# A change to a kernel

A Trainium2 kernel in raw Bass. Each change is traced through the code before it is run; then its result is given, and at the end why.

## The inputs

From the reference program:

~~~python
D_MODEL = 1024
BATCH = 1
SEQ = 512
DEPTH = 2
N_MIXERS = 2
EXPAND = 2
D_INNER = EXPAND * D_MODEL
EPS = 1e-6
GLA_HEADS = 4
GLA_KEY_DIM = D_MODEL // 2
GLA_DK = GLA_KEY_DIM // GLA_HEADS
GLA_DV = D_INNER // GLA_HEADS
GLA_GATE_RANK = 16
GLA_GATE_TAU = 16.0
GLA_CHUNK = 64
GLA_IN = 2 * GLA_KEY_DIM + 2 * D_INNER + GLA_GATE_RANK
S5_GROUP = 16
S5_GROUPS = D_INNER // S5_GROUP
S5_STATE = 64
S5_DT_MIN = 1e-3
S5_DT_MAX = 1e-1
S5_IN = 2 * D_INNER
N_GLA = (DEPTH + 1) // 2
N_S5 = DEPTH // 2
DEPTH_2 = 1
N_META = 16
ROPE_THETA = 10000.0
BLOCK_Q = 128
MLA_HEADS = 8
MLA_Q_RANK = 256
MLA_KV_RANK = 128
MLA_NOPE_DIM = 64
MLA_ROPE_DIM = 32
MLA_QK_DIM = MLA_NOPE_DIM + MLA_ROPE_DIM
MLA_V_DIM = 64
DSA_HEADS = 8
DSA_HEAD_DIM = 64
IDX_HEADS = 8
IDX_DIM = 64
TOPK_MAX = 256
MIX_WIDTH = MLA_HEADS * MLA_V_DIM + DSA_HEADS * DSA_HEAD_DIM
C_IN = sum(IN_SIZES)
D_FF_RAW = -(-8 * D_MODEL // 3)
D_FF = -(-D_FF_RAW // 256) * 256
_drawn_inputs = setup_inputs
def setup_inputs(seed=0):
    out = dict(first_inputs(seed))
    for name, value in second_inputs(seed + 1).items():
        if name != "x":
            out[name + "_2"] = value
    return out
def setup_inputs(seed=0):
    import zlib
    import numpy as np
    out = dict(_drawn_inputs(seed))
    spreads = {}
    factors = {'gla_norm': 3.199,
     'gla_head_gain': 5.782,
     's5_norm': 8.0,
     's5_lam_re': 8.0,
     's5_log_dt': 2.708,
     's5_b_re': 3.427,
     's5_b_im': 3.424,
     's5_c_re': 3.442,
     's5_c_im': 3.415,
     's5_b_glu': 8.0,
     'final_norm': 3.691,
     'attn_norm_g_2': 3.568,
     'mla_q_norm_g_2': 8.0,
     'mla_kv_norm_g_2': 8.0,
     'ffn_norm_g_2': 3.735,
     'final_norm_g_2': 2.783}
    for name, (base, spread) in spreads.items():
        noise = np.random.default_rng([zlib.crc32(name.encode()), seed]).standard_normal(out[name].shape)
        drawn = base * np.exp(spread * noise) if base else spread * noise
        out[name] = __import__('jax').numpy.asarray(drawn.astype(out[name].dtype))
    for name, factor in factors.items():
        out[name] = (out[name] * factor).astype(out[name].dtype)
    return out
~~~

## The kernel

This version passes the check below. Parts that the changes do not touch are left out, as marked.

~~~python
import math
from contextlib import ExitStack
import numpy as np
import concourse.bass as bass
from concourse import mybir
F32 = mybir.dt.float32
I32 = mybir.dt.int32
U32 = mybir.dt.uint32
F32R = mybir.dt.float32r
ALU = mybir.AluOpType
ACT = mybir.ActivationFunctionType
AX_X = mybir.AxisListType.X
P = 128
T = 512
D = 1024
KD = D // P
# ... lines 17 to 19 left out
KI = DI // P
G_Q, G_K, G_V, G_Z, G_R = 0, 512, 1024, 3072, 5120
NPAIR = T // P
# ... lines 23 to 33 left out
BESIDE = [DENSE[3 * b:3 * b + 3] for b in range(9)] + [DENSE[27:]]
# ... lines 35 to 38 left out
T2 = T + NM
HALF = T2 // 2
TPAD = 640
# ... lines 42 to 84 left out
    for width, rows, oc, os, op in ((DHD, range(P), R_C, R_S, R_P), (MROPE, range(P), R_MC, R_MS, R_MP)):
# ... lines 86 to 96 left out
        self.t, self.loads, self.slot = t, loads, t % 2
class Plan:
    def __init__(self):
        self.loads, self.tiles, self.last_use, self.value = [], {}, [], []
# ... lines 101 to 117 left out
def build(nc, a, out):
# ... lines 119 to 163 left out
    for stage, m in S5_LAST:
        s5_tile(stage, m)
    S5_LOAD = s5_load["s5_u", 0]
    S5_END = S5_LOAD + KI + KD
# ... lines 168 to 181 left out
    plan.tile("ckv", ld)
# ... lines 183 to 189 left out
    for _ in range(2):
        plan.tile("uqr", ld)
    for _ in range(MH // 2):
# ... lines 193 to 195 left out
    for _ in range(MH // 2):
        plan.tile("ukn", ld)
    for _ in range(3):
# ... lines 199 to 202 left out
        plan.tile("ffn_up", ld)
    for m in range(KD):
        plan.tile("ffn_down", *[plan.load((wdn[:, 11 * j:11 * j + 11, m * P:(m + 1) * P], 0, (11, P))) for j in range(2)])
    tiles = plan.tiles
# ... lines 207 to 213 left out
    SPLITS, VALS, split_at, val_at = {}, {}, 0, 0
    for name, k, counted in (("gla", KD, 0), ("o", KI, 1), ("s5", KD, 0), ("g", KI, 0), ("z", KI, 1),
                             ("attn", KD, 0), ("cq", 2, 1), ("ckv", 1, 1), ("oa", KD, 0), ("ffn", KD, 0), ("h", KF, 0)):
        SPLITS[name] = (split_at, k)
# ... lines 218 to 227 left out
    with ExitStack() as ctx:
# ... lines 229 to 245 left out
        ring_lo, _ = place("ring_lo", [P, NSLOT, SLOT], ring_off, F32R)
# ... lines 247 to 256 left out
        ssq = keep("ssq", [P, T2])
# ... lines 258 to 265 left out
        HTh, _ = place("HTh", [P, KD, T], lo, F32R)
        HTl, _ = place("HTl", [P, KD, T], lo + 16 * K1, F32R)
        QG, _ = place("QG", [P, GH, T], lo + 32 * K1)
        KG, _ = place("KG", [P, GH, T], lo + 40 * K1)
        LA, _ = place("LA", [P, GH, T], lo + 48 * K1)
        ATT = LA
        KE, _ = place("KE", [P, NPAIR, GH * GDK], lo + 56 * K1)
        V, _ = place("V", [P, NPAIR, DI], lo + 64 * K1)
        xtok, _ = place("xtok", [P, NPAIR, D], lo + 64 * K1)
# ... lines 275 to 282 left out
        S, _ = place("S", [P, 3, GH * GDV], lo + 96 * K1)
        O, _ = place("O", [P, NPAIR, KI, P], lo + 64 * K1)
        Ol, _ = place("Ol", [P, NPAIR, KI, P], lo + 64 * K1, F32R)
        Oh, _ = place("Oh", [P, KI, T], lo + 96 * K1, F32R)
        SZ, _ = place("SZ", [P, 2, T], lo + 32 * K1)
        hsum, _ = place("hsum", [P, GH, T], lo + 40 * K1)
        gmask, o = place("gmask", [P, T], lo + 128 * K1)
        dec, _ = place("dec", [P, GH, NCH], o)
# ... lines 291 to 298 left out
        r8f8, _ = place("r8f8", [P, 2, P], pvr_off)
# ... lines 300 to 326 left out
        rs5, _ = place("rs5", [P, T], lo + 124 * K1)
        M_tmp, o = place("M_tmp", [P, BG, NB1], lo + 126 * K1)
        GS, _ = place("GS", [P, BG, P], o)
        YB = sq[:, 0, 0:T]
        SZ5 = [rs1[:, 0:T], ssq[:, 0:T]]
        Z, _ = place("Z", [P, KI, T], lo + 16 * K1)
        Zl = [place("Zl0", [P, KI // 2, T], lo + 64 * K1, F32R)[0], place("Zl1", [P, KI // 2, T], lo, F32R)[0]]
        Ul, _ = place("Ul", [P, KI, T], lo + 64 * K1, F32R)
        Uh, _ = place("Uh", [P, KI - GA, T], lo + 96 * K1, F32R)
        UAh, _ = place("UAh", [P, GA, T], lo, F32R)
        UAl, _ = place("UAl", [P, GA, T], lo + 48 * K1, F32R)
        ygate, _ = place("ygate", [P, T], lo + 128 * K1)
# ... lines 339 to 353 left out
        OAh, _ = place("OAh", [P, KD, T], u2_lo, F32R)
# ... lines 355 to 366 left out
        CK, _ = place("CK", [P, T2], att_lo)
# ... lines 368 to 376 left out
        QR, _ = place("QR", [P, 2, T], oa_lo)
# ... lines 378 to 380 left out
        CKh, o = place("CKh", [P, TPAD], o, F32R)
        CKl, o = place("CKl", [P, TPAD], o, F32R)
        ro, o = place("ro", [P, 2, T2], o)
        OA, o = place("OA", [P, KD, T], oa_lo)
        OAl, _ = place("OAl", [P, KD, T], oa_lo, F32R)
        PT2, o = place("PT2", [P, 2, TPAD], o)
        U3h, _ = place("U3h", [P, KD, T], lo, F32R)
        U3l, o = place("U3l", [P, KD, T], att_lo, F32R)
        HF, _ = place("HF", [P, KF, T], o)
# ... lines 390 to 394 left out
        FO, _ = place("FO", [P, KD, T], lo)
        OT, _ = place("OT", [P, NPAIR, D], att_lo)
        PS = ctx.enter_context(nc.psum_tensor("PS", [P, 4, 512], F32))
# ... lines 398 to 401 left out
        tile_done = sem("tile_done")
# ... lines 403 to 409 left out
        val_ready, xhi_ready, xlo_ready = sem("val_ready"), sem("xhi_ready"), sem("xlo_ready")
# ... lines 411 to 448 left out
        pT_ps, pT_sb, pv_out_ps, oa_ready = sem("pT_ps"), sem("pT_sb"), sem("pv_out_ps"), sem("oa_ready")
# ... lines 450 to 457 left out
        def scores(m, head):
            n = keys(PAIRS[m][1])
# ... lines 460 to 462 left out
        def split(ap, i):
            n = keys(i)
            return ap.rearrange("p (h n) -> p h n", h=1 if n <= 512 else 2)
        ROTATIONS = [(QI[:, j, :], 0, P, NM, R_C, tiles["qi"][j]) for j in range(4)]
# ... lines 467 to 477 left out
        PAIRS = []
        for i in range(NPAIR):
            for kind in ("dsa", "mla") if i == 0 else ("mla", "dsa"):
                PAIRS += [(kind, i, hp) for hp in range(4)]
        FIRST_MLA = PAIRS.index(("mla", 0, 0))
        XT_PAIR = len(PAIRS) - KD - 1
# ... lines 484 to 496 left out
        def parts_view(n, shape, at=0):
            return slot_view(n, shape, at, ring_hi), slot_view(n, shape, at, ring_lo)
        def both(pair, *index):
            return tuple(x[index] for x in pair)
        WIDE = [name for name in NORMS if NORMS[name][2] >= 4]
        def summed(name, i):
            return sum(NORMS[other][2] - 1 for other in WIDE[:WIDE.index(name)]) + max(i, 1)
        def token_tiles(width):
            return [(j, min(P, width - j * P)) for j in range((width + P - 1) // P)]
        CK_PARTS = {"cq": (0, T, lambda: PS[:, 1, 0:T]), "ckv": (4, T2, lambda: scale_rows(T2))}
# ... lines 507 to 532 left out
        def norm_applied(eng, name):
            if name == "ck":
                eng.wait_ge(xlo_ready, sum(SPLITS["ckv"]))
            elif name in SPLITS:
                eng.wait_ge(xlo_ready, sum(SPLITS[name]))
# ... lines 538 to 543 left out
        def pe_program(pe):
            def weights_in(n):
                low_parts(pe, n)
            def open_tile(tile):
                weights_in(tile.loads[0])
                if tile.t >= 2:
                    pe.wait_ge(slot_free[tile.slot], tile.t // 2)
            def product(dst, w, x, start, stop):
                pe.matmul(dst, w[0], x[0], start=start, stop=False)
                pe.matmul(dst, w[0], x[1], start=False, stop=False)
                return pe.matmul(dst, w[1], x[0], start=False, stop=stop)
            def feature_tile(tile, weights, rhs, nk, width=T, rows=P, split=None, beside=None):
                open_tile(tile)
                for k in range(nk):
                    if split:
                        pe.wait_ge(xlo_ready, SPLITS[split][0] + k + 1)
                    w, x = weights(k), rhs(k)
                    if width == T:
                        m = product(PS[0:rows, 2 * tile.slot, 0:T], w, x, k == 0, k == nk - 1)
                    else:
                        for h in range(2):
                            m = product(PS[0:rows, 2 * tile.slot + h, 0:HALF], w, tuple(y[:, h * HALF:(h + 1) * HALF] for y in x),
                                        k == 0, k == nk - 1)
                    if k == nk - 1:
# ... lines 568 to 586 stand in the diff
                        w = parts_view(tile.loads[0], (KD, 2 * P))
                        feature_tile(tile, lambda k: both(w, slice(None), k, slice((i % 2) * P, (i % 2 + 1) * P)), rhs, KD, width,
                                     beside=beside and (lambda k: beside(i, k)))
                    if then and (i > 0 or not first):
                        for done_i in (0, 1) if first and i == 1 else (i,):
                            then(done_i)
            def single_stage(stage, rhs, split=None):
                for i, tile in enumerate(tiles[stage]):
                    w = parts_view(tile.loads[0], (KI, P))
                    feature_tile(tile, lambda k: both(w, slice(None), k), rhs, KI, split=split if i == 0 else None)
# ... lines 597 to 599 left out
            def token_stage(stage, x, ntiles, then=None):
                for i, tile in enumerate(tiles[stage]):
                    first = 2 * (i % ((ntiles + 1) // 2))
                    count = min(2, ntiles - first)
                    for j in range(2):
                        open_tile(tile) if j == 0 else weights_in(tile.loads[1])
                        w = parts_view(tile.loads[j], (4, T))
                        for b in range(count):
                            for k in range(4):
                                m = product(PS[:, 2 * tile.slot + b, :], x(4 * j + k, first + b), both(w, slice(None), k),
# ... lines 610 to 612 left out
                        else:
                            m.then_inc(tile_done, 1)
                        if then:
                            then(i, j)
            def norm_sums(name, width):
# ... lines 618 to 621 left out
                for j, w in token_tiles(width):
                    m = pe.matmul(PA[0:w, 3, j:j + 1], ssq[:, j * P:j * P + w], con[:, C_ONE:C_ONE + 1], start=True, stop=True)
# ... lines 624 to 645 left out
            first = tiles["gla_q"][:2]
            wh, wl = parts_view(first[0].loads[0], (KD, 2 * P))
            pe.wait_ge(whi_ready, 1)
            pe.wait_ge(xT_even, 2)
            for k in range(KD):
                pe.wait_ge(xlo_ready, SPLITS["gla"][0] + k + 1)
                for i, tile in enumerate(first):
# ... lines 653 to 655 left out
            weights_in(first[0].loads[0])
            for i, tile in enumerate(first):
                for k in range(KD):
                    m = pe.matmul(PS[:, 2 * tile.slot, 0:T], wl[:, k, i * P:(i + 1) * P], HTh[:, k, :], start=False, stop=k == KD - 1)
                m.then_inc(tile_done, 1)
            for i, tile in enumerate(tiles["gla_q"][2:]):
                w = parts_view(tile.loads[0], (KD, 2 * P))
                feature_tile(tile, lambda k: both(w, slice(None), k, slice(i * P, (i + 1) * P)), lambda k: both(HTp, slice(None), k), KD)
            norm_sums("gla", T)
            pair_stage("gla_k", lambda k: both(HTp, slice(None), k), then=lambda i: norm_rows("gla", T) if i == 0 else None)
            w = parts_view(tiles["gla_r"][0].loads[0], (KD, P))
            feature_tile(tiles["gla_r"][0], lambda k: both(w, slice(None), k), lambda k: both(HTp, slice(None), k), KD)
# ... lines 668 to 671 left out
            token_stage("gla_v", lambda k, b: both(HTp, slice(None), k, slice(b * P, (b + 1) * P)), NPAIR)
# ... lines 673 to 736 left out
            pair_stage("gla_z", lambda k: both(HTp, slice(None), k), then=lambda i: head_rows() if i == 0 else None,
                       beside=lambda i, k: head_sums() if i == 0 and k == 4 else None)
            single_stage("gla_out", lambda k: (Oh[:, k, :], Ol[:, :, k, :]), split="o")
            pe.wait_ge(pt_sb, 2)
            def dense(stage, m, k0, k1):
                tile = tiles[stage][m]
                if k0 == 0:
                    open_tile(tile)
                w = parts_view(tile.loads[0], (KD, 2 * P))
                for k in range(k0, k1):
                    if stage == "glu_a" and m == 0:
                        pe.wait_ge(xlo_ready, SPLITS["g"][0] + k + 1)
                    if stage == "s5_u" and m == 0:
                        pe.wait_ge(xlo_ready, SPLITS["s5"][0] + k + 1)
# ... lines 751 to 753 left out
                if k1 == KD:
                    ins.then_inc(tile_done, 1)
# ... lines 756 to 821 left out
            for b in range(NBATCH):
                beside = BESIDE[b]
# ... lines 824 to 847 left out
            for i, tile in enumerate(tiles["s5_glu"]):
                w = parts_view(tile.loads[0], (KD, 2 * P))
                if i == 0:
                    pe.wait_ge(xlo_ready, sum(SPLITS["g"]))
# ... lines 852 to 906 left out
            def ck_sums():
# ... lines 908 to 910 left out
                for name, parts in (("cq", (sq[:, s0 % 2, :], sq[:, (s0 + 1) % 2, :])), ("ckv", (ssq,))):
# ... lines 912 to 917 left out
            def ck_rows():
                pe.wait_ge(rstd_ready, NORMS["ck"][1] + 1)
                pe.wait_ge(ro_read, FIRST_QS)
                for name in ("cq", "ckv"):
# ... lines 922 to 932 left out
            pair_stage("qi", queries, split="attn", then=after_qi, between=lambda k: fin_sums() if k == 4 else None)
            w = parts_view(tiles["kk"][0].loads[0], (KD, KRW))
            feature_tile(tiles["kk"][0], lambda k: both(w, slice(None), k, slice(0, KKW)), keyed, KD, T2, KKW)
            rotate(2)
            feature_tile(tiles["ckv"][0], lambda k: both(w, slice(None), k, slice(KKW, KRW)), keyed, KD, T2)
            rotate(3)
            def head_weights(i):
                if i == 0:
                    rotate(4)
                    read_out(pe, tiles["ckv"][0])
# ... lines 943 to 960 left out
            pair_stage("cq", queries, then=head_weights, beside=beside_cq)
            pair_stage("qs", queries, beside=beside_qs)
# ... lines 963 to 965 left out
            pair_stage("ks", keyed, T2, then=lambda i: rotate(FIRST_QS + i))
# ... lines 967 to 969 left out
            token_stage("vs", tokens, 5, then=lambda i, j: rotate(FIRST_QS + 4 + 2 * i + j) if 2 * i + j < 5 else None)
            norm_applied(pe, "ck")
            w = parts_view(tiles["uqr"][0].loads[0], (2, MH * MQK))
            for i, tile in enumerate(tiles["uqr"]):
                feature_tile(tile, lambda k: both(w, slice(None), k, slice(MH * MNOPE + i * P, MH * MNOPE + (i + 1) * P)),
                             lambda k: both((CQh, CQl), slice(None), k), 2)
            for i, tile in enumerate(tiles["uqn"]):
                feature_tile(tile, lambda k: both(w, slice(None), k, slice(i * P, (i + 1) * P)),
                             lambda k: both((CQh, CQl), slice(None), k), 2)
                if i < 2:
                    rotate(FIRST_QR + i)
            w = parts_view(tiles["ukn"][0].loads[0], (MH * P,))
            pe.wait_ge(pad_zero, 4)
            for i, tile in enumerate(tiles["ukn"]):
                feature_tile(tile, lambda k: both(w, slice(None), slice(i * P, (i + 1) * P)),
                             lambda k: (CKh[:, 0:T2], CKl[:, 0:T2]), 1, T2)
            for i, tile in enumerate(tiles["ukvv"]):
                open_tile(tile)
                for b in range(2 if i < 2 else 1):
                    t0 = (2 * i + b) * P
                    m = product(PS[:, 2 * tile.slot + b, :], (CKh[:, t0:t0 + P], CKl[:, t0:t0 + P]),
                                both(w, slice(None), slice(MH * MNOPE, MH * P)), True, True)
                m.then_inc(tile_done, 1)
            def scored(p):
                kind, i, hp = PAIRS[p]
# ... lines 995 to 1006 left out
                for b in range(scores(p, 0).shape[1]):
# ... lines 1008 to 1010 left out
                    for h in range(2):
                        r = slice(h * 64, h * 64 + 64)
                        dst = scores(p, h)[:, b, :]
                        if kind == "mla":
# ... lines 1015 to 1018 left out
            def transposed(p):
                i = PAIRS[p][1]
                if p > 0:
                    pe.wait_ge(pT_sb, p)
                if i + 2 > 4 and p >= 2:
                    pe.wait_ge(oa_ready, p - 1)
# ... lines 1025 to 1030 left out
            def with_values(p):
                kind, i, hp = PAIRS[p]
                pe.wait_ge(pT_sb, p + 1)
                if p >= 2:
                    pe.wait_ge(oa_ready, p - 1)
                vals = Vm if kind == "mla" else VS
# ... lines 1037 to 1039 left out
                                        PT2[:, h, j * P:(j + 1) * P], start=j == 0, stop=j == i + 1)
                ins.then_inc(pv_out_ps, 1)
            for p in range(len(PAIRS) + 3):
                if p < len(PAIRS):
                    scored(p)
                if 2 <= p < len(PAIRS) + 2:
# ... lines 1046 to 1052 stand in the diff
                for k, b in [(k, b) for k in range(KD) for b in range(2)] if i == 0 else [(k, b) for b in range(2) for k in range(KD)]:
                    if i == b == 0:
                        pe.wait_ge(xlo_ready, SPLITS["ffn"][0] + k + 1)
                    m = product(PS[:, 2 * tile.slot + b, :], both(w, slice(None), b * KD + k), both((U3h, U3l), slice(None), k),
                                k == 0, k == KD - 1)
                    if i == 1 and b == 0 and k == KD - 1:
                        norm_rows("ffn", T)
                m.then_inc(tile_done, 1)
# ... lines 1061 to 1069 left out
            for i, tile in enumerate(tiles["ffn_down"]):
                for j in range(2):
                    open_tile(tile) if j == 0 else weights_in(tile.loads[1])
                    w = parts_view(tile.loads[j], (11, P))
                    for k in range(11 * j, 11 * j + 11):
                        if i == 0:
                            pe.wait_ge(xlo_ready, SPLITS["h"][0] + k + 1)
                        m = product(PS[:, 2 * tile.slot, :], both(w, slice(None), k - 11 * j), (hfh(k), HFl[:, k, :]),
# ... lines 1078 to 1082 left out
                m.then_inc(tile_done, 1)
            to_tokens(KD - 1)
            pe.wait_ge(squares_summed, summed("fin2", KD - 1))
            for j in range(NPAIR):
                m = pe.matmul(PS[:, 1, j:j + 1], ssq[:, j * P:(j + 1) * P], con[:, C_ONE:C_ONE + 1], start=True, stop=True)
            m.then_inc(sq_used, KD)
        def act_program(act):
# ... lines 1090 to 1114 left out
            def output_squares(stage, name, src):
                for i, tile in enumerate(tiles[stage]):
                    split_weights(tile.loads[-1] + 1)
# ... lines 1118 to 1120 left out
                    act.wait_ge(tile_done, tile.t + 1)
# ... lines 1122 to 1125 left out
            def split_weights(upto):
                while done[0] <= min(upto, len(plan.loads) - 1):
                    n = done[0]
                    done[0] += 1
                    act.wait_ge(landed[n % NSLOT], plan.value[n])
                    act.activation(ring_hi[:, n % NSLOT, 0:plan.size[n]], ring[:, n % NSLOT, 0:plan.size[n]], ACT.Copy)\
                        .then_inc(whi_ready, 1)
            def high(name, i, src, dst):
                if name in VALS:
                    act.wait_ge(val_ready, VALS[name] + i + 1)
                act.activation(dst, src, ACT.Copy).then_inc(xhi_ready, 1)
            def high_normed(name, dst, width=T):
                for i in range(SPLITS[name][1]):
                    high(name, i, sq[:, i % 2, 0:width], dst(i))
            def evac(tile, dst, func=ACT.Copy, rows=P, **kw):
                split_weights(tile.loads[-1] + 1)
                act.wait_ge(tile_done, tile.t + 1)
# ... lines 1143 to 1169 left out
            split_weights(0)
# ... lines 1171 to 1185 left out
            split_weights(1)
# ... lines 1187 to 1198 left out
            split_weights(tiles["gla_r"][0].loads[-1] + 1)
            def value(i):
                tile = tiles["gla_v"][i]
                split_weights(tile.loads[-1] + 1)
                act.wait_ge(tile_done, tile.t + 1)
# ... lines 1204 to 1207 left out
                if i % 2 == 1:
                    split_weights(tile.loads[-1] + 2)
            split_weights(tiles["gla_v"][0].loads[1])
# ... lines 1211 to 1248 left out
            split_weights(tiles["gla_z"][0].loads[-1] + 1)
# ... lines 1250 to 1254 left out
            for i, tile in enumerate(tiles["gla_z"]):
                split_weights(tile.loads[-1] + 1 + i % 2)
# ... lines 1257 to 1268 left out
            for i, tile in enumerate(tiles["gla_out"]):
                split_weights(tile.loads[-1] + 1)
# ... lines 1271 to 1273 left out
                act.wait_ge(tile_done, tile.t + 1)
            high_gained(KD - 1)
            square("s5", KD - 1, XT[:, KD - 1, :], T)
            split_weights(S5_LOAD + 1)
# ... lines 1278 to 1288 left out
            def part_tile(m):
                tile = tiles["glu_a"][m]
                n = KI + m
                act.wait_ge(tile_done, tile.t + 1)
# ... lines 1293 to 1347 left out
            split_weights(S5_LOAD + 2)
# ... lines 1349 to 1356 left out
            for b in range(NBATCH):
# ... lines 1358 to 1360 left out
                split_weights(s5_used[b] + 2)
# ... lines 1362 to 1371 left out
                if b == GA + 1:
                    act.wait_ge(gelu_done, GA)
                    for i in range(GA):
                        high("g", i, U[:, i, :], fresh(i)[0])
# ... lines 1376 to 1386 left out
            for i in range(GA, 12):
                high("g", i, U[:, i, :], fresh(i)[0])
            def last_out(m):
                split_weights(tiles["glu_a"][m].loads[0] + 1)
                tile_out("glu_a", m)
            last_out(12)
            for b in range(12, NBATCH):
                gelu(b)
            act.wait_ge(gelu_done, NBATCH)
            for i in range(12, NBATCH):
# ... lines 1397 to 1402 stand in the diff
            for i, tile in enumerate(tiles["s5_glu"]):
                split_weights(tile.loads[-1] + 1)
                read_out(act, tile)
                act.activation(sq[:, i % 2, 0:T], sq[:, i % 2, 0:T], ACT.Sigmoid, bias=pv[:, PV_BGLU + i:PV_BGLU + i + 1])\
                    .then_inc(sig_ready, 1)
                if i + 2 < KI:
                    part_load(i + 2)
                if i > 0:
                    high("z", i - 1, Z[:, i - 1, :], zh(i - 1))
            high("z", KI - 1, Z[:, KI - 1, :], zh(KI - 1))
# ... lines 1413 to 1424 left out
            for i, tile in enumerate(tiles["s5_out"]):
                split_weights(tile.loads[-1] + 1)
# ... lines 1427 to 1429 left out
                    act.wait_ge(mt_ps, 1)
                    act.activation(Mm[:], PA[:, 2, 0:KD * NM].rearrange("p (k m) -> p k m", k=KD), ACT.Copy).then_inc(mt_sb, 1)
                if i == 6:
                    act.wait_ge(mg_ready, 1)
                    act.activation(U2h[:, :, 0:NM], Mg[:], ACT.Copy).then_inc(mh_ready, 1)
# ... lines 1435 to 1440 stand in the diff
            m.then_inc(std_ready, 1)
            act.wait_ge(var_ready, 1)
            for rows, cols in token_blocks(T2):
                m = act.activation(st[rows, 1, cols], st[rows, 1, cols], ACT.Sqrt, scale=1.0 / D, bias=con[rows, C_EPS:C_EPS + 1])
            m.then_inc(std_ready, 1)
            def wide(tile, dst, rows=slice(0, P)):
                split_weights(tile.loads[-1] + 1)
                act.wait_ge(tile_done, tile.t + 1)
                act.activation(dst.rearrange("p (h n) -> p h n", h=2), PS[rows, 2 * tile.slot:2 * tile.slot + 2, 0:HALF], ACT.Copy)\
                    .then_inc(slot_free[tile.slot], 1)
            for i, tile in enumerate(tiles["qi"]):
                evac(tile, QI[:, i, :])
            tile = tiles["kk"][0]
            split_weights(tile.loads[-1] + 1)
            act.wait_ge(tile_done, tile.t + 1)
# ... lines 1456 to 1459 left out
            split_weights(tiles["cq"][0].loads[-1] + 1)
# ... lines 1461 to 1475 left out
            for tile in (*tiles["ckv"], *tiles["cq"]):
# ... lines 1477 to 1480 left out
            act.activation(ssq[:, 0:T2], CK[:], ACT.Square).then_inc(sq_ready, 1)
            link(act.activation(warm[:], con[:, C_EPS:C_EPS + 1], ACT.Sqrt))
            rectified()
            act.wait_ge(sq_used, s0 + 3)
            act.activation(rsc[:, 0:4], PS[:, 3, 0:4], ACT.Sqrt, scale=1.0 / MQR, bias=con[:, C_EPS:C_EPS + 1])
            for rows, cols in token_blocks(T2):
                here = slice(4 + cols.start, 4 + cols.stop)
                m = act.activation(rsc[rows, here], PS[rows, 3, here], ACT.Sqrt, scale=1.0 / MKR, bias=con[rows, C_EPS:C_EPS + 1])
# ... lines 1489 to 1500 stand in the diff
                split_weights(tile.loads[-1] + 1)
                act.wait_ge(tile_done, tile.t + 1)
                for b in range(2 if i < 2 else 1):
                    m = act.activation(VS[:, 2 * i + b, :], PS[:, 2 * tile.slot + b, :], ACT.Copy, scale=st[:, 2, 2 * i + b:2 * i + b + 1])
                m.then_inc(slot_free[tile.slot], 1)
            for i, tile in enumerate(tiles["uqr"]):
                evac(tile, QR[:, i, :], scale=-MQK ** -0.5)
            for i, tile in enumerate(tiles["uqn"]):
                act.wait_ge(tile_done, tile.t + 1)
# ... lines 1510 to 1512 left out
            for i, tile in enumerate(tiles["ukn"]):
                act.wait_ge(tile_done, tile.t + 1)
# ... lines 1515 to 1518 left out
                if i == 1:
                    split_weights(tiles["attn_out"][0].loads[0])
            def exponentials(p):
                nk = keys(PAIRS[p][1])
# ... lines 1523 to 1526 left out
            def copy_transposed(p):
                i = PAIRS[p][1]
                act.wait_ge(pT_ps, p + 1)
                if p > 0:
                    act.wait_ge(pv_out_ps, p)
                n = min(i + 2, 4) * P
                ins = act.activation(PT2[:, :, 0:n], PS[:, 0:2, 0:n], ACT.Copy)
# ... lines 1534 to 1547 stand in the diff
                act.activation(U3h[:, i, :], XT[:, i, :], ACT.Copy, scale=pv[:, PV_FFN + i:PV_FFN + i + 1]).then_inc(xhi_ready, 1)
                square("ffn", i, XT[:, i, :], T)
            for i, tile in enumerate(tiles["attn_out"]):
                split_weights(tile.loads[-1] + 1)
                if i > 0:
                    ffn_parts(i - 1)
                act.wait_ge(tile_done, tile.t + 1)
# ... lines 1555 to 1560 stand in the diff
                act.activation(SF[:, i % 2, :], SF[:, i % 2, :], ACT.Silu).then_inc(silu_ready, 1)
                if i > 0:
                    act.wait_ge(h_ready, i)
                    high("h", i - 1, HF[:, i - 1, :], hfh(i - 1))
            act.wait_ge(h_ready, KF)
            high("h", KF - 1, HF[:, KF - 1, :], hfh(KF - 1))
            for i, tile in enumerate(tiles["ffn_down"]):
                split_weights(tile.loads[-1] + 1)
# ... lines 1569 to 1575 left out
                act.wait_ge(tile_done, tile.t + 1)
# ... lines 1577 to 1585 left out
        def dve_program(dve):
# ... lines 1587 to 1591 left out
            def low(name, i, src, hi, lo_):
                dve.wait_ge(xhi_ready, SPLITS[name][0] + i + 1)
                dve.tensor_tensor(lo_, src, hi.bitcast(F32), ALU.subtract).then_inc(xlo_ready, 1)
            def sum_squares(name, i, width=T):
                s0, _, k = NORMS[name]
                if i > 0:
# ... lines 1598 to 1600 left out
                    tt(ssq[:, 0:width], sq[:, (s0 + i - 1) % 2, 0:width] if i == 1 else ssq[:, 0:width],
# ... lines 1602 to 1610 left out
            def norm(name, src, dst, gain, width, then=None):
                scales(name, width)
                for i in range(NORMS[name][2]):
                    dve.scalar_tensor_tensor(out=dst(i), in0=src(i), scalar=pv[:, gain + i:gain + i + 1], in1=scale_rows(width),
                                             op0=ALU.mult, op1=ALU.mult).then_inc(normed, 1)
                    if then:
                        then(i)
            def norm_split(name, src, hi, lo_, gain, width, r=None):
                r = scale_rows(width) if r is None else r
                k = SPLITS[name][1]
                for i in range(k + 1):
                    if i < k:
                        if i >= 2:
                            dve.wait_ge(xlo_ready, SPLITS[name][0] + i - 1)
                        dve.scalar_tensor_tensor(out=sq[:, i % 2, 0:width], in0=src(i), scalar=pv[:, gain + i:gain + i + 1],
                                                 in1=r[:, 0:width], op0=ALU.mult, op1=ALU.mult).then_inc(val_ready, 1)
                    if i > 0:
                        low(name, i - 1, sq[:, (i - 1) % 2, 0:width], hi(i - 1), lo_(i - 1))
# ... lines 1629 to 1637 left out
            def input_low(k):
                dve.wait_ge(xhi_ready, SPLITS["gla"][0] + k + 1)
                stt(out=HTl[:, k, :], in0=XT[:, k, :], scalar=pv[:, PV_GLA + k:PV_GLA + k + 1], in1=HTh[:, k, :].bitcast(F32),
                    op0=ALU.mult, op1=ALU.subtract).then_inc(xlo_ready, 1)
# ... lines 1642 to 1663 left out
            dve.wait_ge(tile_done, tile.t + 1)
# ... lines 1665 to 1791 left out
            def gate(i):
                tile = tiles["gla_z"][i]
                dve.wait_ge(tile_done, tile.t + 1)
# ... lines 1795 to 1832 left out
            def low_gained(i):
                read_out(dve, tiles["gla_out"][i])
                dve.wait_ge(xhi_ready, SPLITS["s5"][0] + i + 1)
                stt(out=sn(HT5l[:, i, :]), in0=by_block(XT[:, i, :]), scalar=pv[:, PV_S5 + i:PV_S5 + i + 1],
                    in1=sn(HT5h[:, i, :].bitcast(F32)), op0=ALU.mult, op1=ALU.subtract).then_inc(xlo_ready, 1)
            for i, tile in enumerate(tiles["gla_out"]):
# ... lines 1839 to 1847 left out
                dve.wait_ge(tile_done, tile.t + 1)
# ... lines 1849 to 1912 left out
            def scaled(stage, m):
                tile = tiles[stage][m]
                dve.wait_ge(tile_done, tile.t + 1)
# ... lines 1916 to 1962 left out
            for i, tile in enumerate(tiles["s5_glu"]):
# ... lines 1964 to 1966 left out
                else:
                    dve.wait_ge(xlo_ready, SPLITS["g"][0] + i + 1)
# ... lines 1969 to 1974 left out
                dve.wait_ge(tile_done, tile.t + 1)
# ... lines 1976 to 1989 left out
            def fin_low(i):
                dve.wait_ge(xhi_ready, SPLITS["attn"][0] + i + 1)
                stt(out=U2l[:, i, NM:T2], in0=XT[:, i, :], scalar=g12[:, i:i + 1], in1=U2h[:, i, NM:T2].bitcast(F32),
                    op0=ALU.mult, op1=ALU.subtract).then_inc(xlo_ready, 1)
# ... lines 1994 to 2007 left out
            for i, tile in enumerate(tiles["s5_out"]):
                dve.wait_ge(tile_done, tile.t + 1)
# ... lines 2010 to 2026 left out
            dve.memset(CKh[:, T2:TPAD].bitcast(F32), 0.0).then_inc(pad_zero, 1)
# ... lines 2028 to 2048 left out
            def scaled_out(tile, dst, rows=slice(0, P)):
                dve.wait_ge(tile_done, tile.t + 1)
                tt(halves(dst, 2), PS[rows, 2 * tile.slot:2 * tile.slot + 2, 0:HALF], halves(cs[rows, :], 2), ALU.mult)\
                    .then_inc(slot_free[tile.slot], 1)
            def latent_queries(i):
                tile = tiles["cq"][i]
                dve.wait_ge(tile_done, tile.t + 1)
# ... lines 2056 to 2079 left out
            scaled_out(tiles["ckv"][0], CK[:])
# ... lines 2081 to 2130 left out
            stt(out=ssq[:, 0:T2], in0=CK[:], scalar=pv[:, PV_GKV:PV_GKV + 1], in1=CK_PARTS["ckv"][2](),
                op0=ALU.mult, op1=ALU.mult).then_inc(val_ready, 1)
            for k in range(2):
                low("cq", k, sq[:, k, 0:T], CQh[:, k, :], CQl[:, k, :])
            low("ckv", 0, ssq[:, 0:T2], CKh[:, 0:T2], CKl[:, 0:T2])
# ... lines 2136 to 2138 left out
            for n, rounds in zip(range(FIRST_QS, len(ROTATIONS)), (5, 5, 4, 4, 4, 4, 3, 2, 1, 0, 0)):
                rotate(n)
                select(rounds)
                if n == FIRST_QR - 1:
                    dve.wait_ge(roped, FIRST_QR)
                    dve.wait_ge(tile_done, tiles["vs"][-1].t + 1)
                    dve.tensor_copy(Km[MNOPE:MQK, :, :], KR[MNOPE:MQK, :].unsqueeze(1).broadcast_to([MROPE, MH, T2])).then_inc(kr_copied, 1)
            for tile in tiles["ukvv"]:
                i = tile.t - tiles["ukvv"][0].t
                nb = 2 if i < 2 else 1
                dve.wait_ge(tile_done, tile.t + 1)
                dve.tensor_copy(Vm[:, 2 * i:2 * i + nb, :], PS[:, 2 * tile.slot:2 * tile.slot + nb, :]).then_inc(slot_free[tile.slot], 1)
            def output(p):
                kind, i, hp = PAIRS[p]
                dve.wait_ge(pv_out_ps, p + 1)
                dve.tensor_copy(OA[:, (0 if kind == "mla" else 4) + hp, i * P:(i + 1) * P], PS[:, 2 + p % 2, 2 * P:3 * P])\
                    .then_inc(oa_ready, 1)
# ... lines 2156 to 2160 left out
            for p, (kind, i, hp) in enumerate(PAIRS):
                if p >= 4:
                    output(p - 4)
                nk = keys(i)
                bias = causal(i) if kind == "mla" else acc_of(i)
# ... lines 2166 to 2168 left out
                for h in range(2):
                    n = 2 * p + h
                    dve.tensor_tensor_reduce(split(PB[:, n % 6, 0:nk], i), scores(p, h), split(bias, i), 1.0, -TAKEN, ALU.add, ALU.min,
                                             mx[:, n % 6, 0:1]).then_inc(reduced, 1)
                if 0 < p <= 3 * TOPK // 16:
                    select(1)
                inverse_sums(p)
                if 0 <= p - XT_PAIR < KD:
                    k = p - XT_PAIR
# ... lines 2178 to 2191 stand in the diff
                dve.wait_ge(tile_done, tile.t + 1)
                tt(XT[:, i, :], XT[:, i, :], PS[:, 2 * tile.slot, :], ALU.add).then_inc(slot_free[tile.slot], 1)
                sum_squares("ffn", i - 1)
                if i > 0:
                    ffn_low(i - 1)
# ... lines 2197 to 2201 left out
            for i, tile in enumerate(tiles["ffn_up"]):
                dve.wait_ge(tile_done, tile.t + 1)
                tt(SF[:, i % 2, :], PS[:, 2 * tile.slot, :], rs1[:], ALU.mult).then_inc(gate_ready, 1)
                tt(HF[:, i, :], PS[:, 2 * tile.slot + 1, :], rs1[:], ALU.mult).then_inc(slot_free[tile.slot], 1)
                if i > 0:
                    low("h", i - 1, HF[:, i - 1, :], hfh(i - 1), HFl[:, i - 1, :])
# ... lines 2208 to 2210 left out
            low("h", KF - 1, HF[:, KF - 1, :], hfh(KF - 1), HFl[:, KF - 1, :])
            for i, tile in enumerate(tiles["ffn_down"]):
                sum_squares("fin2", i - 1)
                dve.wait_ge(tile_done, tile.t + 1)
# ... lines 2215 to 2223 left out
        def pool_program(pool):
# ... lines 2225 to 2230 left out
            def split_weights(upto):
                while done[0] <= min(upto, len(plan.loads) - 1):
                    n = done[0]
                    done[0] += 1
                    if n in DVE_LOADS:
                        continue
                    at = slice(0, plan.size[n])
                    pool.wait_ge(whi_ready, n + 1)
                    pool.tensor_tensor(ring_lo[:, n % NSLOT, at], ring[:, n % NSLOT, at], ring_hi[:, n % NSLOT, at].bitcast(F32),
                                       ALU.subtract).then_inc(wlo_ready, 1)
                    low_parts(pool, n)
            split_weights(S5_LOAD)
            pool.wait_ge(pw_ready, 1)
            pool.wait_ge(tile_done, tiles["gla_out"][-1].t + 1)
# ... lines 2245 to 2255 left out
            for b in range(DVE_STATES.start):
                p = b % 2
                if b == 1:
                    pool.wait_ge(xt_out, 16)
                    pool.wait_ge(xlo_ready, sum(SPLITS["s5"]))
# ... lines 2261 to 2272 left out
            split_weights(tiles["s5_out"][0].loads[0])
            pool.wait_ge(xlo_ready, sum(SPLITS["z"]))
            pool.dma_start(MT[0:NM, :], a["meta_tokens_2"]).then_inc(mt_in, 16)
            pool.dma_start(rt[:], a["rotary_constants"]).then_inc(rt_in, 16)
            split_weights(tiles["vs"][0].loads[-1])
            pool.wait_ge(acc_used, len(INDEX))
            pool.memset(PB[:], 0.0).then_inc(pb_zero, 1)
            split_weights(tiles["attn_out"][0].loads[0])
            for n in range(2 * MH * NPAIR):
                nk = keys(PAIRS[n // 2][1])
# ... lines 2283 to 2285 left out
            split_weights(len(plan.loads) - 1)
        def sp_program(sp):
            def factor_loads(b):
                gs = slice(b * BG, (b + 1) * BG)
                if b == 0:
                    sp.wait_ge(tile_done, tiles["gla_z"][-1].t + 1)
# ... lines 2292 to 2316 left out
            for n, parts in enumerate(plan.loads):
                if n >= NSLOT:
                    if n - NSLOT in HALVES:
                        sp.wait_ge(half_used, HALVES.index(n - NSLOT) + 1)
                    else:
                        sp.wait_ge(tile_done, plan.last_use[n - NSLOT] + 1)
# ... lines 2323 to 2336 left out
                while S5_LOAD + 4 <= n < S5_END and batches < NBATCH and s5_used[batches] + 3 <= n + 1:
                    beside_batch(batches)
                    batches += 1
                if n == S5_END - 1:
# ... lines 2341 to 2343 left out
                if n == S5_END:
# ... lines 2345 to 2347 left out
                if n in (S5_END, S5_END + 1, S5_END + 2, S5_END + 3):
                    q = slice(4 * (n - S5_END), 4 * (n - S5_END) + 4)
                    sp.dma_start(Z[:, q, :], z_dram.rearrange("(k p) n -> p k n", p=P)[:, q, :]).then_inc(z_in[n - S5_END], 16)
# ... lines 2351 to 2388 left out
~~~

## The check

Each version is built for the chip and then run in the instruction-level simulator with its race detector on. The run must end, and the outputs must be finite and agree with the reference within bounds. A version can fail by a data race, a semaphore race, a deadlock, NaN or inf, wrong values, a read of memory that it has not written, or a refusal by the build. The simulator fills memory that was never written with NaN and refuses most reads of bytes that still belong to an earlier tile.

## Change 1, to the kernel above

~~~diff
--- before.py
+++ after.py
@@ -568,19 +568,24 @@
                         m.then_inc(tile_done, 1)
                     if beside:
                         beside(k)
-            def pair_stage(stage, rhs, width=T, split=None, then=None, beside=None, between=None):
+            def pair_stage(stage, rhs, width=T, split=None, then=None, beside=None, between=None, bank_read=None):
                 first = tiles[stage][:2] if split else []
-                for tile in first:
-                    open_tile(tile)
-                for k in range(KD if split else 0):
-                    pe.wait_ge(xlo_ready, SPLITS[split][0] + k + 1)
-                    for i, tile in enumerate(first):
-                        w = parts_view(tile.loads[0], (KD, 2 * P))
-                        m = product(PS[:, 2 * tile.slot, 0:T], both(w, slice(None), k, slice(i * P, (i + 1) * P)), rhs(k),
-                                    k == 0, k == KD - 1)
-                        if k == KD - 1:
-                            m.then_inc(tile_done, 1)
-                    if between:
+                early = KD // 2
+                for i, k in ([(0, k) for k in range(early)] + [(1, k) for k in range(early)]
+                             + [(i, k) for k in range(early, KD) for i in range(2)] if split else []):
+                    tile = first[i]
+                    if k == 0:
+                        open_tile(tile)
+                        if bank_read:
+                            bank_read(tile)
+                    if i == 0:
+                        pe.wait_ge(xlo_ready, SPLITS[split][0] + k + 1)
+                    w = parts_view(tile.loads[0], (KD, 2 * P))
+                    m = product(PS[:, 2 * tile.slot, 0:T], both(w, slice(None), k, slice(i * P, (i + 1) * P)), rhs(k),
+                                k == 0, k == KD - 1)
+                    if k == KD - 1:
+                        m.then_inc(tile_done, 1)
+                    if between and i == 1:
                         between(k)
                 for i, tile in enumerate(tiles[stage]):
                     if i >= len(first):
@@ -1046,7 +1051,10 @@
                     transposed(p - 2)
                 if p >= 3:
                     with_values(p - 3)
-            pair_stage("attn_out", lambda k: both((OAh, OAl), slice(None), k), split="oa")
+            def outputs_read(tile):
+                if tile.slot == 1:
+                    pe.wait_ge(oa_ready, len(PAIRS) - 1)
+            pair_stage("attn_out", lambda k: both((OAh, OAl), slice(None), k), split="oa", bank_read=outputs_read)
             for i, tile in enumerate(tiles["ffn_up"]):
                 open_tile(tile)
                 w = parts_view(tile.loads[0], (2 * KD, P))
@@ -1397,6 +1405,7 @@
                 high("g", i, U[:, i, :], fresh(i)[0])
             for m in range(13, KI):
                 last_out(m)
+            split_weights(S5_END + 1)
             for i in range(2):
                 act.wait_ge(z_out[i], 16 * KI)
                 part_load(i)
@@ -1435,6 +1444,7 @@
                 act.wait_ge(tile_done, tile.t + 1)
             fin_parts(KD - 1)
             link(act.activation(warm[:], con[:, C_EPS:C_EPS + 1], ACT.Sqrt))
+            split_weights(tiles["qi"][2].loads[0])
             act.wait_ge(sq_used, NORMS["fin"][0] + KD)
             for rows, cols in token_blocks(T2):
                 m = act.activation(st[rows, 0, cols], PA[rows, 3, cols], ACT.Sqrt, scale=1.0 / D, bias=con[rows, C_EPS:C_EPS + 1])
@@ -1489,12 +1499,13 @@
             m.then_inc(std_ready, 1)
             link(act.activation(warm[:], con[:, C_EPS:C_EPS + 1], ACT.Exp))
             for i, tile in enumerate(tiles["qs"]):
-                for _ in range(2 if i == 0 else 4):
+                for n in range(2 if i == 0 else 4):
                     rectified()
+                    if i == 2 and n == 0:
+                        high("ckv", 0, ssq[:, 0:T2], CKh[:, 0:T2])
                 evac(tile, QS[:, i, :], scale=-DHD ** -0.5)
                 if i == 1:
                     high_normed("cq", lambda i: CQh[:, i, :])
-                    high("ckv", 0, ssq[:, 0:T2], CKh[:, 0:T2])
             for i, tile in enumerate(tiles["ks"]):
                 wide(tile, KS[:, i, :])
             for i, tile in enumerate(tiles["vs"]):
@@ -1534,14 +1545,18 @@
                 if i + 2 > 4:
                     ins = act.activation(PT2[:, :, n:n + P], PS[:, 2 + p % 2, 0:2 * P].rearrange("p (h n) -> p h n", h=2), ACT.Copy)
                 ins.then_inc(pT_sb, 1)
+            def output_parts(i):
+                act.wait_ge(oa_ready, PAIRS.index(("mla" if i < 4 else "dsa", NPAIR - 1, i % 4)) + 1)
+                high("oa", i, OA[:, i, :], OAh[:, i, :])
             for p in range(len(PAIRS) + 2):
                 if p < len(PAIRS):
                     exponentials(p)
                 if p >= 2:
                     copy_transposed(p - 2)
-            for i in range(KD):
-                act.wait_ge(oa_ready, len(PAIRS) - (KD - 1 - i) if i >= 4 else PAIRS.index(("mla", NPAIR - 1, i)) + 1)
-                high("oa", i, OA[:, i, :], OAh[:, i, :])
+                if p >= len(PAIRS) - 2:
+                    output_parts(p - len(PAIRS) + 2)
+            for i in range(4, KD):
+                output_parts(i)
             split_weights(tiles["attn_out"][0].loads[0] + NSLOT - 1)
             def ffn_parts(i):
                 read_out(act, tiles["attn_out"][i])
@@ -1555,6 +1570,7 @@
             ffn_parts(KD - 1)
             split_weights(tiles["ffn_up"][0].loads[-1] + 1)
             std("ffn", T, D)
+            split_weights(tiles["ffn_up"][0].loads[-1] + 2)
             for i, tile in enumerate(tiles["ffn_up"]):
                 split_weights(tile.loads[-1] + 1)
                 act.wait_ge(gate_ready, i + 1)
@@ -2178,14 +2194,15 @@
                     stt(out=XT[:, k, :], in0=XT[:, k, :], scalar=pv[:, PV_FIN + k:PV_FIN + k + 1], in1=rs1[:], op0=ALU.mult, op1=ALU.mult)\
                         .then_inc(normed, 1)
             assert chosen[0] == NPAIR * (TOPK // 8)
-            for p in range(len(PAIRS) - 4, len(PAIRS)):
-                output(p)
+            for i in range(4):
+                output(len(PAIRS) - 4 + i)
+                low("oa", i, OA[:, i, :], OAh[:, i, :], OAl[:, i, :])
             def ffn_low(i):
                 read_out(dve, tiles["attn_out"][i])
                 dve.wait_ge(xhi_ready, SPLITS["ffn"][0] + i + 1)
                 stt(out=U3l[:, i, :], in0=XT[:, i, :], scalar=pv[:, PV_FFN + i:PV_FFN + i + 1], in1=U3h[:, i, :].bitcast(F32),
                     op0=ALU.mult, op1=ALU.subtract).then_inc(xlo_ready, 1)
-            for i in range(KD):
+            for i in range(4, KD):
                 low("oa", i, OA[:, i, :], OAh[:, i, :], OAl[:, i, :])
             norm_applied(dve, "fin")
             for i, tile in enumerate(tiles["attn_out"]):
~~~

### Trace

1. Hunks in order.
 - `pair_stage`: product order for a split stage, place of `open_tile`, new `bank_read`. Touches banks 0 and 2 of PS, `xlo_ready`, `slot_free`, and affects `qi` and `attn_out`.
 - `attn_out` call: `outputs_read` waits on `oa_ready`.
 - ACT: `split_weights(S5_END + 1)` before the part loads.
 - ACT: `split_weights(tiles["qi"][2].loads[0])` before the `sq_used` wait.
 - ACT: `high("ckv", ...)` moved past one `rectified()` of `qs` tile 2. Touches ssq, CKh, `xhi_ready`.
 - ACT: `output_parts(0..3)` moved into the attention loop. Touches OA, OAh, `xhi_ready`.
 - ACT: `split_weights(... + 2)` after `std("ffn")`.
 - DVE: `low("oa", 0..3)` interleaved with `output(28..31)`. Touches OAl, PS banks 2 and 3.

2. Product order. KD = 8 and early = 4 give (0,0..3), (1,0..3), then (0,4), (1,4), up to (0,7), (1,7). The conditional expression covers the whole sum of lists, so an unsplit stage gets an empty list. Each tile sees k = 0..7 once, with start at 0 and stop at 7, and the two tiles lie in different banks (`2 * tile.slot`), so one `start` cannot clear the other's bits. The `xlo_ready` wait is made at i = 0 for each k, always before (1,k). `tile_done` still rises for tile 0, then tile 1. `between(4)` runs after (1,4), where both tiles have had k = 4, as before.

3. `open_tile` of the second tile moves later. Can a product touch bank 2·slot before its wait? No: k == 0 opens it first. Both tiles use `w = parts_view(tile.loads[0], (KD, 2 * P))` with slices i = 0 and 1.

4. Attention pair numbers. NPAIR = 4 gives 32 pairs; for i = 3, mla is 24..27 and dsa 28..31. `output(p)` reads bank 2 + p%2, so output(30) reads bank 2 and output(31) bank 3. With `low` now interleaved, `xlo_ready` for k = 0 no longer implies that all outputs were read. Does the PE then write bank 2 under a DVE read? A slot 1 tile waits `oa_ready` for 31, which covers outputs 0..30, the last reader of bank 2. Bank 3 is not written by `attn_out`, whose width is T. A slot 0 tile writes bank 0, last read by `copy_transposed(31)`; `with_values(31)` waited `pT_sb` for 32. The PE wait therefore separates the accesses by bank, as the Trainium skill's PSUM page demands.

5. Which slot comes first depends on `attn_out[0].t`. If slot 1 is first, the wait for 31 precedes all `attn_out` products. output(30) needs low(0) and low(1), neither of which needs an `attn_out` product, so either parity is live.

6. ACT loop tail. `output_parts(p - 30)` runs for p = 30, 31, 32, 33 with i = 0..3, waiting `oa_ready` for 25, 26, 27, 28. Those come from output(24..27), in DVE iterations 28..31. At ACT p = 30, output(24) needs `pv_out_ps` 25, hence `pT_sb` 25, given at ACT p = 26. At p = 31, output(25) in iteration 29 does not need exponentials beyond those already issued. At p = 33, output(27) opens iteration 31, and exponentials(31) already ran at p = 31. No cycle shows.

7. DVE tail against ACT and PE.
 - output(28), then low(0) waits for ACT p = 30: met by step 6.
 - output(29) needs `pv_out_ps` 30, from with_values(29), which needs `pT_sb` 30, from ACT p = 31. Then low(1), also ACT p = 31.
 - output(30) needs with_values(30). On the PE that follows transposed(31), which waits `oa_ready` 30, given by output(29), and `pT_sb` 31, from ACT p = 32. `copy_transposed(30)` needs transposed(30), which waits `oa_ready` 29, given by output(28).
 - low(2) needs `output_parts(2)`, only `oa_ready` 27.
 - output(31) needs `pT_sb` 32, given by `copy_transposed(31)` at ACT p = 33, ahead of `output_parts(3)`. Its wait `pv_out_ps` 31 is met by with_values(30), ahead of with_values(31) on the PE.
 The chain ends.

8. Data of OA. Row i (0..3) is complete after output(24 + i), exactly the new wait of `output_parts(i)`. OAl shares `oa_lo` with OA, so low(i) overwrites OA row i. It waits `xhi_ready` for i + 1, after the ACT read. output(29..31) write rows 5..7, disjoint from rows 0..3. For i = 4..7 the waits are 29..32, equal to the old `len(PAIRS) - (KD - 1 - i)`.

9. OAh starts at `u2_lo` and is now written while attention runs. What else lives there is left out. The wait on `tiles["vs"][-1]` before the Km copy suggests that Km reuses the U2 space. Are mla operands still being read? At ACT p = 30, `exponentials(30)` has run; the DVE reduction reads scores(30), and on the PE scores(30) follow scored(27), the last mla use of Km and its queries. The lines carrying the exponential's own wait are left out, but it consumes the reduced PB and mx. For Vm, `copy_transposed(28)` waits `pv_out_ps` 28, after with_values(27), its last reader. QS, KS and the first blocks of VS are written while `vs` still reads the U2 operands, since `evac`, `wide` and the first `vs` copy precede its end, so they cannot lie over U2. The plausible tenants are all finished; the layout itself is unseen.

10. `xhi_ready` order: all oa increments still come from ACT as 0..7, after ckv, and no other `high` falls inside the attention loop. `xlo_ready` from DVE stays 0..7. Waits keep one meaning each.

11. ckv. Order on ACT is cq 0, cq 1, one `rectified()`, then ckv, matching SPLITS. DVE waits for cq twice, then ckv, so it holds one rectification longer. Could that `rectified()` need an accumulation that DVE makes only after low("ckv")? Its body and DVE's accumulation lines are left out. Any accumulation placed before the ckv `stt` was already limited to earlier rectifications. A hang would need the buffering to be exactly exhausted; the printed lines do not show that. ssq keeps its value, since low("ckv") reads it on DVE afterwards.

12. `split_weights(S5_END + 1)`. The first `s5_glu` trip asks for the same load, only later. Load S5_END + 1 waits for the last use of S5_END + 1 - NSLOT, a dense load for any NSLOT of at least 2, and `last_out(15)` has passed the end of those tiles. SP's extra waits at S5_END are left out; needing a `part_load` there would be a cycle, but the Z load shown consumes stored z data, already issued by the last tile outputs.

13. `qi[2].loads[0]` is the second qi load, L + 1. It replaces a load no later than the last `s5_out` load for NSLOT of at least 2, and ACT has waited for `tile_done` of that tile. The first `evac` of qi asks for L + 1 anyway. For ffn, F0 + 2 replaces at latest an attn_out load if NSLOT is 3 or more, and F0 if it is 2. Tile F0 needs only splits already issued. Neither is a cycle. ring_hi is rewritten only after `landed`, which follows SP's `tile_done` wait.

14. Weighing. The riskiest new access is the OAh write inside the attention loop, with the PE writing bank 2 beside the outputs. The second is closed by `pe.wait_ge(oa_ready, len(PAIRS) - 1)`, the first by `act.wait_ge(pv_out_ps, p)` and the reduction order before it. Residual risk lies in the unseen layout and in step 11. The forecast is that the version passes.

Verdict before the run: it passes the check (chance of passing: 84 in 100).

### Result

The version passed the check. It also gave the right result on a Trainium2 chip.

## Why change 1 passed

A near version failed with a data race:

~~~text
PsumBankConflict: PSUM bank conflict (core 0): PE WRITE(PS) and the earlier DVE READ(PS) both use PSUM bank 2, partitions 0-31, and nothing orders them: the earlier instruction is DVE instruction #1315 and engine PE is only synchronized with DVE instructions through #1313.
Prior Instruction I-13914 : DVE TensorCopy wait:S[pv_out_ps]>=31 out=[dt.float32@OA_166_set+3456:[[4096, 128], [1, 128]]] in=[dt.float32@PS_set+1280:[[2048, 128], [1, 128]]]  update:S[oa_ready]++1
[cut]
~~~

From that version to this one:

~~~diff
--- before.py
+++ after.py
@@ -569,5 +569,5 @@
                     if beside:
                         beside(k)
-            def pair_stage(stage, rhs, width=T, split=None, then=None, beside=None, between=None):
+            def pair_stage(stage, rhs, width=T, split=None, then=None, beside=None, between=None, bank_read=None):
                 first = tiles[stage][:2] if split else []
                 early = KD // 2
@@ -577,4 +577,6 @@
                     if k == 0:
                         open_tile(tile)
+                        if bank_read:
+                            bank_read(tile)
                     if i == 0:
                         pe.wait_ge(xlo_ready, SPLITS[split][0] + k + 1)
@@ -1050,5 +1052,8 @@
                 if p >= 3:
                     with_values(p - 3)
-            pair_stage("attn_out", lambda k: both((OAh, OAl), slice(None), k), split="oa")
+            def outputs_read(tile):
+                if tile.slot == 1:
+                    pe.wait_ge(oa_ready, len(PAIRS) - 1)
+            pair_stage("attn_out", lambda k: both((OAh, OAl), slice(None), k), split="oa", bank_read=outputs_read)
             for i, tile in enumerate(tiles["ffn_up"]):
                 open_tile(tile)
~~~

The easiest break was PSUM bank 2. The change places `low("oa", i, ...)` between the last `output` calls, so an early `xlo_ready` no longer shows that all outputs were read. The passing kernel ran every `output` before the first `low`, which protected the bank.

The near version lacks only `bank_read` and `outputs_read`. Its message names a DVE TensorCopy waiting `pv_out_ps` >= 31. That is `output(30)`: OA offset 3456 = 6*512 + 3*128, and PS offset 1280 = 2*512 + 256, in bank 2. PE was synchronized only through #1313, against the copy's #1315, likely `output(29)` through the `oa_ready` wait for 30. The PE write is not identified; it is likely the k = 0 product of the first tile, in slot 1, because a wait for the second `low` would have synchronized PE through #1314, and a wait for the third or any later one would already cover `output(30)`.

`pe.wait_ge(oa_ready, len(PAIRS) - 1)` waits for 31, hence for `output(30)`, before a slot 1 tile writes bank 2. `output(31)` reads bank 3, which this stage does not write. The deciding rule is in the Trainium skill's PSUM page and in the message: different engines' accesses to one bank and quadrant must be ordered, even at different addresses.

The trace in hindsight. The forecast was right. Step 4 decided it: it found the lost ordering, put `output(30)` in bank 2 and closed it with the wait for 31. Steps 5 and 7 rightly showed that this wait creates no cycle. Step 9 rested on an unseen layout, step 11 on the unseen bodies of `rectified` and the DVE accumulation, and steps 12 and 13 on an unprinted NSLOT and, for step 12, left-out SP waits. The pass settles those doubts for this build in the simulator; the chip's right result separately supports the output there. The near version's behaviour on a chip is not run.

To carry over. When split or low-part work is interleaved with the last PSUM evacuations, recheck whether the semaphore the next matmul stage waits on still implies that every reader of its destination bank has finished. If it does not, look for a separate wait that counts the last reader of that bank.
